# A change to a kernel

A Trainium2 kernel in Tile. Each change is traced through the code before it is run; then its result is given, and at the end why.

## The inputs

From the reference program:

~~~python
D_MODEL = 1024
BATCH = 1
SEQ = 256
DEPTH = 2
GRID_W = 64
EPS = 1e-6
NA_HEADS = 8
NA_HEAD_DIM = 64
NA_WIN_R = 8
NA_WIN_C = 16
NA_QCOLS = 16
NA_KCOLS = 2 * NA_WIN_C
GLA_HEADS = 4
GLA_DK = 64
GLA_DV = 128
GLA_GATE_RANK = 16
GLA_GATE_TAU = 16.0
GLA_CHUNK = 64
MLA_HEADS = 4
MLA_Q_RANK = 256
MLA_KV_RANK = 256
MLA_NOPE = 128
MLA_ROPE = 64
MLA_V = 128
MLA_QBLOCK = 128
ROPE_THETA = 10000.0
D_FF = 2816
N_BRANCH = 3
NA_W = NA_HEADS * NA_HEAD_DIM
GLA_QK_W = GLA_HEADS * GLA_DK
GLA_V_W = GLA_HEADS * GLA_DV
MLA_QK_HEAD = MLA_NOPE + MLA_ROPE
MLA_V_W = MLA_HEADS * MLA_V
IN_SPLITS = (NA_W, NA_W, NA_W,
             GLA_QK_W, GLA_QK_W, GLA_V_W, GLA_V_W, GLA_GATE_RANK, GLA_GATE_RANK,
             MLA_Q_RANK, MLA_KV_RANK, MLA_ROPE,
             N_BRANCH * D_MODEL)
D_IN = 6752
HEAD_DIM = 64
D_MIX = D_MODEL
FOX_HEADS = D_MIX // (4 * HEAD_DIM)
FOX_WIDTH = FOX_HEADS * HEAD_DIM
CONV_CH = D_MIX // 4
CONV_TAPS = 31
NSA_HEADS = D_MIX // (2 * HEAD_DIM)
def setup_inputs(seed=0):
    out = dict(first_inputs(seed))
    for name, value in second_inputs(seed + 1).items():
        if name != "x":
            out[name + "_2"] = value
    return out
def setup_inputs(seed=0):
    import zlib
    import numpy as np
    out = dict(_drawn_inputs(seed))
    spreads = {}
    factors = {'na_q_norm': 7.321,
     'na_k_norm': 7.357,
     'na_rpb': 3.915,
     'gla_gf_bias': 3.577,
     'gla_gb_bias': 3.606,
     'mla_cq_norm': 8.0,
     'mla_ckv_norm': 8.0,
     'mla_q_norm': 8.0,
     'mla_k_norm': 8.0,
     'norm_g_2': 6.583,
     'conv_b_2': 6.529,
     'conv_ln_g_2': 8.0,
     'conv_ln_b_2': 8.0,
     'cmp_pe_k_2': 8.0,
     'cmp_pe_v_2': 4.428,
     'final_g_2': 7.493,
     'gla_gb_up': 2.815}
    for name, (base, spread) in spreads.items():
        noise = np.random.default_rng([zlib.crc32(name.encode()), seed]).standard_normal(out[name].shape)
        drawn = base * np.exp(spread * noise) if base else spread * noise
        out[name] = jnp.asarray(drawn.astype(out[name].dtype))
    for name, factor in factors.items():
        out[name] = (out[name] * factor).astype(out[name].dtype)
    return out
~~~

## The kernel

This version passes the check below. Parts that the changes do not touch are left out, as marked.

~~~python
from contextlib import ExitStack
import numpy as np
import concourse.bass as bass
import concourse.tile as tile
from concourse import mybir
from concourse.masks import make_identity
F32 = mybir.dt.float32
F32R = mybir.dt.float32r
BF16 = mybir.dt.bfloat16
U32 = mybir.dt.uint32
AF = mybir.ActivationFunctionType
OP = mybir.AluOpType
AX = mybir.AxisListType
P = 128
T = 256
D = 1024
KD = 8
FF = 2816
NF = 22
W2CUT = ((0, 7), (7, 7), (14, 8))
# ... lines 21 to 27 stand in the diff
        self.at, self.parts, self.n = {}, [], 0
    def add(self, name, a):
        a = np.asarray(a, np.float32).reshape(P, -1)
        self.at[name] = (self.n, self.n + a.shape[1])
        self.parts.append(a)
        self.n += a.shape[1]
# ... lines 34 to 94 left out
def lay(I):
    I = {k: np.asarray(v) for k, v in I.items()}
    A = {}
    A["x"] = I["x"][0].T.reshape(KD, P, T).transpose(1, 0, 2)
    f13, f2 = [], []
    for l in range(2):
        for f in ("ffn1", "ffn2"):
            w = np.stack([I[f + "_w1"][l].reshape(KD, P, NF, P), I[f + "_w3"][l].reshape(KD, P, NF, P)])
            f13.append(w.transpose(3, 0, 2, 1, 4).reshape(2 * NF, P, KD * P))
            w = I[f + "_w2"][l].reshape(NF, P, KD, P)
            f2.append(w.transpose(2, 1, 0, 3).reshape(KD, P, FF))
    A["f13"], A["f2"] = np.stack(f13), np.stack(f2)
    def aform(w, per):
        n = w.shape[1]
        return w.reshape(KD // per, per, P, n).transpose(0, 2, 1, 3).reshape(KD // per, P, per * n)
# ... lines 110 to 115 left out
    for l in range(2):
# ... lines 117 to 127 left out
        mG.append(bform(col(12), 1).reshape(3, KD, P, 1024))
# ... lines 129 to 195 left out
def fl(a):
    n = len(a.shape)
    return a if n == 2 else a.rearrange("p a b -> p (a b)" if n == 3 else "p a b c -> p (a b c)")
def cut(a, n):
    return a.rearrange("p (n d) -> p n d", n=n)
def wide(a, n):
    return a.unsqueeze(2).broadcast_to([a.shape[0], a.shape[1], n])
def over(a, n):
    return a.unsqueeze(1).broadcast_to([a.shape[0], n, a.shape[1]])
def tok(tb):
    return slice(tb * P, (tb + 1) * P)
class Kernel:
    LOOK = 2
    def __init__(s, es, tc, i, names, dump=None):
        s.tc, s.nc, s.i, s.names, s.dump = tc, tc.nc, i, names, dump or (lambda *a: None)
        s.V, s.A, s.G, s.T = tc.nc.vector, tc.nc.scalar, tc.nc.gpsimd, tc.nc.tensor
        s.cp = es.enter_context(tc.tile_pool(name="cp", bufs=1))
        s.wp = es.enter_context(tc.tile_pool(name="wp", bufs=2))
        s.kp = es.enter_context(tc.tile_pool(name="kp", bufs=2))
        s.pd = es.enter_context(tc.tile_pool(name="pd", bufs=3, space=bass.MemoryType.PSUM))
        s.pa = es.enter_context(tc.tile_pool(name="pa", bufs=5, space=bass.MemoryType.PSUM))
        s.tasks, s.now, s.todo = [], 0, []
    def C(s, name, shape, dt=F32):
        return s.cp.tile(shape, dt, tag=name, name=name)
    def W(s, tag, shape, dt=F32, bufs=2):
        return s.kp.tile(shape, dt, tag=tag, name=tag, bufs=bufs)
    def K2(s, name, shape, dt=F32):
        return s.kp.tile(shape, dt, tag="k2", name=name, bufs=12)
    def B4(s, name, shape, dt=F32):
        return s.kp.tile(shape, dt, tag="b4", name=name, bufs=13)
# ... lines 226 to 233 left out
    def stream(s, slabs):
        s.slabs, s.loaded, s.ready, s.pos = slabs, [], [], 0
# ... lines 236 to 248 left out
    def convert(s, n=1):
# ... lines 250 to 264 left out
        if n > 1:
            s.todo += [lambda f=f, p=p: f(*p) for p in parts for f in (high, low)]
        else:
            s.todo += [lambda f=f: [f(*p) for p in parts] for f in (high, low)]
        s.ready.append((H, L))
    def flush(s):
        while s.todo:
            s.todo.pop(0)()
    def start(s, g, load):
# ... lines 274 to 281 left out
        for k in range(KD):
            s.xn(k, g())
            if k in (0, 3):
                s.todo.pop(0)()
                s.todo.pop(0)()
        s.convert(2)
        s.flush()
    def take(s, ahead=True):
        s.flush()
        r = s.ready.pop(0)
# ... lines 292 to 297 left out
    def spawn(s, gen, delay=2):
        t = [s.now + delay, gen]
        s.tasks.append(t)
        return t
    def tick(s):
        s.now += 1
        if s.todo:
            s.todo.pop(0)()
        for t in list(s.tasks):
            if t[0] <= s.now and t in s.tasks:
                s.step(t)
    def step(s, t):
        d = next(t[1], None)
        if d is None:
            s.tasks.remove(t)
        else:
            t[0] = s.now + d
    def begin(s, gen):
        t = s.spawn(gen)
        s.step(t)
        return t
    def busy(s, ts):
        return any(t in s.tasks for t in ts)
    def need(s, ts):
        while s.busy(ts):
            s.tick()
    def mm3(s, out, lh, ll, rh, rl, start, stop):
        s.T.matmul(out, lh, rh, start=start, stop=False)
        s.T.matmul(out, lh, rl, start=False, stop=False)
# ... lines 327 to 330 left out
    def rs(s, out, ss, n):
        s.G.tensor_scalar(out, ss, 1.0 / n, EPS, OP.mult, OP.add)
        s.G.tensor_tensor(out, out, s.mhalf[:, : out.shape[-1]], OP.pow)
# ... lines 334 to 342 left out
    def xss(s, k):
        if k == 0:
            s.ss = s.W("ss", [P, T], bufs=1)
            s.G.tensor_tensor(s.ss, s.xT[:, k], s.xT[:, k], OP.mult)
        else:
            q = s.W("sq256", [P, T])
            s.G.tensor_tensor(q, s.xT[:, k], s.xT[:, k], OP.mult)
            s.G.tensor_tensor(s.ss, s.ss, q, OP.add)
    def stats(s, delay=3):
        ss = s.ss
        m, rb = s.m, s.rb = s.W("m", [P, 2]), s.W("rb", [P, T])
        def run():
            p = s.S()
            for tb in range(2):
                s.T.matmul(p[:, tb:tb + 1], ss[:, tok(tb)], s.ones[:, :1], start=True, stop=True)
            yield 1
            ms = s.W("ms", [P, 2])
            s.V.tensor_scalar(ms, p[:, :2], 1.0 / D, EPS, OP.mult, OP.add)
            s.G.tensor_tensor(m, ms, s.mhalf[:, :2], OP.pow)
            yield 1
            dg = s.W("dg", [P, 2, P], bufs=1)
            for tb in range(2):
                s.V.tensor_scalar(dg[:, tb], s.ident, m[:, tb:tb + 1], None, OP.mult)
            yield 1
            p = s.S()
            for tb in range(2):
                s.T.matmul(p[:, tok(tb)], s.ones, dg[:, tb], start=True, stop=True)
            yield 1
            s.A.activation(rb, p[:, :T], AF.Copy)
        s.stat = s.spawn(run(), delay)
        return s.stat
    def group(s, cols, per, evac):
        ps = [s.D(), s.D()]
        for k0 in range(0, KD, per):
            H, L = s.take()
            for tb in range(2):
                o, t = ps[tb][:, :cols], tok(tb)
                for kk in range(per):
                    k, c = k0 + kk, slice(kk * cols, (kk + 1) * cols)
                    s.T.matmul(o, s.xh[:, k, t], H[:, c], start=(k == 0), stop=False)
                    s.T.matmul(o, s.xh[:, k, t], L[:, c], start=False, stop=False)
# ... lines 384 to 390 stand in the diff
            a = slice((at * nk + k) * P, (at * nk + k + 1) * P)
            s.mm3(out, H[:, a], L[:, a], xh(k), xl(k), k == 0, k == nk - 1)
            if k % 4 == 3:
                s.tick()
    def col2(s, late=False):
        p = s.D()
        if not late:
            for c in range(2):
                s.col(p[:, c * T:(c + 1) * T], KD, lambda k: s.xh[:, k], lambda k: s.xl[:, k])
            return p
        ws = [s.take(), s.take(False)]
        for ks in (range(6), range(6, KD)):
            for c, (H, L) in enumerate(ws):
                for k in ks:
                    a = tok(k)
                    s.mm3(p[:, c * T:(c + 1) * T], H[:, a], L[:, a], s.xh[:, k], s.xl[:, k], c + k == 0, c * k == KD - 1)
# ... lines 407 to 410 left out
    def out_proj(s, scale, nextg, first, wait=lambda: None):
        ps = [s.D(), s.D(), s.D(), s.S()]
        for half in (first, 1 - first):
            if half != first:
                wait()
            for j in range(4):
# ... lines 417 to 424 left out
                if j < 3:
                    x = fl(s.xT[:, 2 * j:2 * j + 2])
# ... lines 427 to 434 left out
    def after(s, f, a, b):
# ... lines 436 to 439 left out
        s.begin(run())
    def ffn(s, nextg, delay=3, late=True):
# ... lines 442 to 444 left out
        def gated(f, p):
            while s.busy([s.stat]):
# ... lines 447 to 454 left out
        for f in range(NF):
            s.begin(gated(f, s.col2(late and f == 0)))
        for m in range(KD):
# ... lines 458 to 467 left out
            s.V.scalar_tensor_tensor(s.xT[:, m], t, 0.5, s.xT[:, m], OP.mult, OP.add)
            nextg(m)
    def na_norm(s, g):
        def ev(ps):
            z, sq = ([s.K2(a, [P, 512]) for _ in range(2)] for a in ("z", "sq"))
# ... lines 473 to 482 stand in the diff
            yield 4
            for tb in range(2):
                s.V.tensor_tensor(cut(z[tb], 8), cut(z[tb], 8), wide(r[:, 8 * tb:8 * tb + 8], 64), OP.mult)
            yield 2
            pt = [s.trans(z[tb], 4) for tb in range(2)]
# ... lines 488 to 490 left out
        return ev
    def na_k(s, l):
# ... lines 493 to 495 left out
            s.A.activation(s.kbd[0:64, :, 0, tok(tb)], pt[0:64], AF.Copy, scale=gk[0:64])
            s.V.tensor_scalar(s.kbd[64:128, :, 1, tok(tb)], pt[64:128], gk[64:128], None, OP.mult)
        return s.group(512, 2, s.na_norm(g))
    def na_q(s, l):
        s.na_qT = s.B4("na_qT", [P, 4, T])
        def g(tb, pt):
            s.A.activation(s.na_qT[:, :, tok(tb)], pt, AF.Copy)
        return s.group(512, 2, s.na_norm(g))
    def scaled(s, dst):
# ... lines 505 to 512 stand in the diff
        s.nc.gpsimd.dma_start(bias.rearrange("p h r c -> p (h r c)"), s.i["rpb"][l, pair])
        for h in range(2):
            s.G.tensor_tensor(bias[:, h], bias[:, h], over(s.c("window"), 6), OP.add)
        return bias
    def heads_t(s, Ps):
# ... lines 518 to 531 left out
        s.A.activation(ts[0][:, :w], pts[0][:, :w], AF.Copy)
        s.V.tensor_copy(ts[1][:, :w], pts[1][:, :w])
        return ts
    def na_pair(s, l, pair, bias, y):
        ps = [s.S(), s.S()]
        for tb in range(2):
# ... lines 538 to 544 stand in the diff
        yield 1
        o = s.S()
        for kb in range(2):
            for h in range(2):
                hd = 2 * pair + h
                s.T.matmul(o[h * 64:(h + 1) * 64, :T], s.na_v[:, kb, hd * 64:(hd + 1) * 64], PT[h][:, kb * T:(kb + 1) * T], start=(kb == 0), stop=(kb == 1))
        yield 2
        s.split(y[0][:, pair], y[1][:, pair], o[:, :T])
    def weights(s, ps, ws, bias, gates=None, act=False):
        sts, es, scs = [], [], []
        for tb in range(2):
# ... lines 556 to 561 left out
        for tb in range(2):
# ... lines 563 to 567 left out
        yield from s.normalise(es, sts, ws, gates, act)
        return es
    def normalise(s, es, sts, ws, gates=None, act=False):
        for tb in range(2):
# ... lines 572 to 576 left out
        for tb in range(2):
# ... lines 578 to 583 left out
    def plain_weights(s, ps):
        es, sts = [], [s.W("st", [P, 4], bufs=8) for _ in range(2)]
        for tb in range(2):
            s.V.tensor_reduce(sts[tb][:, :2], cut(ps[tb], 2), AX.X, OP.max, negate=True)
        yield 1
        for tb in range(2):
# ... lines 590 to 594 left out
        yield from s.normalise(es, sts, (T, T))
        return es
    def mla_c(s, l):
        s.cTh, s.cTl = s.B4("cTh", [P, 4, T], F32R), s.B4("cTl", [P, 4, T], F32R)
        def ev(ps):
            z, sq = ([s.K2(a, [P, 512]) for _ in range(2)] for a in ("z", "sq"))
            ss, r = s.W("ss16", [P, 16]), s.W("r16", [P, 16])
            for tb in range(2):
                s.A.activation(z[tb], ps[tb], AF.Copy, scale=s.m[:, tb:tb + 1])
# ... lines 604 to 609 stand in the diff
                s.V.tensor_tensor(cut(z[tb], 2), cut(z[tb], 2), wide(r[:, 2 * tb:2 * tb + 2], T), OP.mult)
            yield 2
            pt = [s.trans(z[tb], 4) for tb in range(2)]
            yield 2
            for tb in range(2):
                s.split(s.cTh[:, :, tok(tb)], s.cTl[:, :, tok(tb)], cut(pt[tb], 4))
        return s.group(512, 2, ev)
    def misc(s, l):
        p = s.D()
# ... lines 619 to 630 stand in the diff
        s.tab = {}
        for nm in ("k", "q"):
            g = s.p1("m%sr" % nm)
            if nm == "k":
                g2 = s.W("mkr2", [P, 64], bufs=1)
                s.G.tensor_scalar(g2, g, sc, None, OP.mult)
                g = g2
            C, Sn = s.W("tabC" + nm, [P, 2, 64], bufs=1), s.W("tabS" + nm, [P, 2, 64], bufs=1)
            lo, hi = slice(0, 32), slice(32, 64)
            s.G.tensor_tensor(C[:, :, lo], co, over(g[:, lo], 2), OP.mult)
            s.G.tensor_tensor(C[:, :, hi], co, over(g[:, hi], 2), OP.mult)
            s.G.tensor_tensor(Sn[:, :, lo], si, over(g[:, hi], 2), OP.mult)
            s.G.tensor_scalar(Sn[:, :, lo], Sn[:, :, lo], -1.0, None, OP.mult)
            s.G.tensor_tensor(Sn[:, :, hi], si, over(g[:, lo], 2), OP.mult)
            s.tab[nm] = (C, Sn)
        s.mgk = s.W("mgk", [P, 1])
        s.V.tensor_scalar(s.mgk, s.p1("mq"), s.p1("mk"), sc, OP.mult, OP.mult)
    def mla_kr(s, l):
        s.mla_tables(l)
        s.krs, s.kro = s.W("krs", [P, 2]), s.W("kro", [P, 2, 64], bufs=1)
        pk = s.S()
        for tb in range(2):
            s.T.transpose(pk[:, tb * 64:(tb + 1) * 64], s.misc_sb[64:128, tok(tb)], s.ident[64:128, 64:128])
        yield 2
        kr = s.W("kr", [P, 2, 64], bufs=1)
        s.A.activation(fl(kr), pk[:, :P], AF.Copy)
# ... lines 657 to 663 stand in the diff
        s.mla_v = s.B4("mla_v", [P, 2, 512])
        r = []
        def up(ps, n, k0):
            H, L = s.take()
            for tb in range(2):
# ... lines 669 to 674 left out
        def r_ev(pr):
            s.A.activation(fl(zr), pr, AF.Copy)
            yield 2
            s.A.activation(fl(sr), fl(zr), AF.Square)
        def q_ev(tb, pn):
            z, sq = s.K2("z", [P, 4, P]), s.K2("sq", [P, 4, P])
            s.A.activation(fl(z), pn, AF.Copy)
            yield 2
            s.A.activation(sq, z, AF.Square)
            yield 2
            ss, r4 = s.W("ss8", [P, 8], bufs=4), s.W("r4", [P, 4], bufs=4)
            s.V.tensor_reduce(ss[:, :4], sq, AX.X, OP.add)
            s.V.tensor_reduce(ss[:, 4:], cut(sr[:, tb], 4), AX.X, OP.add)
# ... lines 688 to 697 stand in the diff
            yield 2
            s.A.activation(s.qnT[:, :, tok(tb)], cut(pt, 4), AF.Copy)
            s.A.activation(s.qrT[:, :, tok(tb)], cut(pu[:, :T], 2), AF.Copy)
        def k_ev(tb, pn):
            z, sq = s.K2("z", [P, 4, P]), s.K2("sq", [P, 4, P])
            s.A.activation(fl(z), pn, AF.Copy)
# ... lines 704 to 706 left out
            ss, r4 = s.W("ss8", [P, 8], bufs=4), s.W("r4", [P, 4], bufs=4)
            s.V.tensor_reduce(ss[:, :4], sq, AX.X, OP.add)
            s.V.tensor_scalar(ss[:, :4], ss[:, :4], s.krs[:, tb:tb + 1], None, OP.add)
            s.rs(r4, ss[:, :4], 192)
            ro = s.K2("ro", [P, 4, 64])
            s.G.tensor_tensor(ro, s.kro[:, tb:tb + 1].broadcast_to([P, 4, 64]), wide(r4, 64), OP.mult)
            yield 2
            s.V.tensor_tensor(z, z, wide(r4, P), OP.mult)
            yield 2
            pt, pu = s.trans(fl(z), 4), s.trans(fl(ro), 2)
# ... lines 717 to 724 left out
        s.begin(r_ev(pr))
        ps = [s.D(), s.D()]
        up(ps, 512, 0)
        for tb in range(2):
            r.append(s.begin(q_ev(tb, ps[tb])))
        ps = [s.D(), s.D()]
        up(ps, 512, 2)
        for tb in range(2):
            s.V.tensor_copy(s.mla_v[:, tb], ps[tb])
        ps = [s.D(), s.D()]
        up(ps, 512, 2)
        for tb in range(2):
            r.append(s.begin(k_ev(tb, ps[tb])))
        return r
    def mla_pair(s, l, pair, y):
        ps = [s.S(), s.S()]
        for tb in range(2):
            s.T.matmul(ps[tb], s.qrT[:, pair, tok(tb)], fl(s.rbd[:, pair]), start=True, stop=False)
            for h in range(2):
                hd = 2 * pair + h
# ... lines 745 to 751 stand in the diff
        yield 1
        o = s.S()
        for h in range(2):
            for kb in range(2):
                s.T.matmul(o[:, h * T:(h + 1) * T], s.mla_v[:, kb, tok(2 * pair + h)], PT[h][:, kb * T:(kb + 1) * T], start=(kb == 0), stop=(kb == 1))
        yield 2
        a = slice(2 * pair, 2 * pair + 2)
        s.split(fl(y[0][:, a]), fl(y[1][:, a]), o)
    def gla_qk(s, l):
        s.qd, s.kd = s.B4("qd", [P, 2, 4, 2, 64]), s.B4("kd", [P, 2, 4, 2, 64])
        m8 = s.W("m8", [P, 2])
        s.V.tensor_scalar(m8, s.m, 0.125, None, OP.mult)
        def qk(ps):
            for tb in range(2):
# ... lines 766 to 773 stand in the diff
        def r(ps):
# ... lines 775 to 781 stand in the diff
            for tb in range(2):
                s.V.scalar_tensor_tensor(s.sg[:, tb], h[tb], 1.0, z[tb], OP.add, OP.mult)
        s.group(512, 2, s.scaled(s.gv))
        return s.group(512, 2, r)
    def gla_decay(s, l):
        g = s.gdec = s.B4("g", [P, 2, 4, 2, 64])
        gf = g.rearrange("p b h r d -> p b (h r d)")
        ps = [s.S(), s.S()]
        for tb in range(2):
            s.T.matmul(ps[tb], s.misc_sb[:, tok(tb)], s.big[:, :512], start=True, stop=True)
        yield 2
        u, a = ([s.K2(n, [P, 512]) for _ in range(2)] for n in ("u", "a"))
        for tb in range(2):
# ... lines 795 to 798 left out
        for tb in range(2):
            s.A.activation(a[tb], a[tb], AF.Exp)
            yield 1
        for tb in range(2):
            s.A.activation(a[tb], a[tb], AF.Ln, bias=s.one)
            yield 2
        for tb in range(2):
            s.V.scalar_tensor_tensor(gf[:, tb], u[tb], 0.0, a[tb], OP.min, OP.subtract)
    def gla(s, l, y, group):
# ... lines 808 to 811 left out
        def decays(tb):
# ... lines 813 to 828 left out
            s.G.tensor_tensor(fr(kend), fr(s.kd), ec, OP.mult)
            pq, pk = s.trans(fr(s.qd), 4), s.trans(fr(s.kd), 4)
            yield 2
            s.V.tensor_tensor(fl(qe[:, tb]), pq, E, OP.mult)
            s.V.tensor_tensor(fl(ke[:, tb]), pk, En, OP.mult)
        d = []
        for tb in range(2):
            d.append(s.begin(decays(tb)))
            yield 4
        while s.busy(d):
            yield 2
        st = [s.B4("gst", [P, 2, 4, P]) for _ in range(2)]
        S = lambda h: st[h // 2][:, h % 2]
        for x in st:
            s.G.memset(x[0:64, :, 0], 0.0)
            s.G.memset(x[64:128, :, 3], 0.0)
        f, b = slice(0, 64), slice(64, 128)
        def states(hp):
            U = [s.S(), s.S()]
            for h in range(2):
                for c in range(4):
                    half, tb, hh = c % 2, c // 2, 2 * hp + h
                    r = (f, b)[half]
                    s.T.matmul(U[half][:, tok(h * 2 + tb)], kend[r, tb, hh].rearrange("p r d -> p (r d)"), s.gv[r, tb, tok(hh)], start=True, stop=True)
# ... lines 853 to 863 left out
        def intra(tb):
# ... lines 865 to 869 left out
            s.V.copy_predicated(s.at[:, tb], over(s.msk[:, :P], 4), cut(pf, 4))
            s.V.copy_predicated(s.at[:, tb], over(s.msk[:, P:], 4), cut(pb, 4))
        d = []
        for x in (states(0), intra(0), states(1), intra(1)):
            d.append(s.begin(x))
            yield 2
        while s.busy(d):
            yield 2
        def result(tb):
            o = s.S()
            for h in range(4):
                s.T.matmul(o[:, tok(h)], s.at[:, tb, h], s.gv[:, tb, tok(h)], start=True, stop=False)
# ... lines 882 to 889 left out
            ss, r4 = s.W("ss8", [P, 8], bufs=4), s.W("r4", [P, 4], bufs=4)
            s.V.tensor_reduce(ss[:, :4], cut(sq, 4), AX.X, OP.add)
            s.rs(r4, ss[:, :4], 128)
            yield 2
            s.V.tensor_tensor(cut(n, 4), cut(t, 4), wide(r4, P), OP.mult)
# ... lines 895 to 898 left out
        for tb in range(2):
            group.append(s.begin(result(tb)))
            yield 2
    def gates(s):
# ... lines 903 to 905 left out
        s.V.tensor_tensor(cut(z, 2), cut(p, 2), over(s.rb, 2), OP.mult)
        s.A.activation(h, z, AF.Tanh, scale=0.5)
        return h
    def branch(s, b, y, tasks):
        for half in range(2):
            gs = [s.gates(), s.gates()]
            s.need(tasks)
            for c2 in range(2):
# ... lines 914 to 922 left out
                if b == 1:
                    s.G.tensor_tensor(mx, mx, t, OP.add)
                else:
                    s.V.tensor_tensor(mx, mx, t, OP.add)
                    a = slice(2 * c2, 2 * c2 + 2)
                    s.begin(s.split_late(fl(s.mh[half][:, a]), fl(s.ml[half][:, a]), mx))
# ... lines 929 to 933 left out
    def mix(s, l, nextg):
        s.big = s.W("big", [P, 1024], bufs=1)
        s.nc.gpsimd.dma_start(s.big, s.i["up"][l])
        s.stats()
        tc_ = s.mla_c(l)
        s.misc(l)
        tk = s.spawn(s.mla_kr(l))
        s.na_v = s.B4("na_v", [P, 2, 512])
        s.group(512, 2, s.scaled(s.na_v))
        s.need([tc_, tk])
        up = s.mla_up(l)
        t_g = s.spawn(s.gla_decay(l), 4)
        y_mla, y_na, y_gla = [], [], []
        g_mla, g_na, g_gla = [], [], []
        ready = []
# ... lines 949 to 954 stand in the diff
                yield 4
            while "na" not in ready or s.busy(na):
                yield 2
            y_na.extend(s.Y())
            b = s.na_bias(l, 0)
            for p in range(4):
                g_na.append(s.begin(s.na_pair(l, p, b, y_na)))
# ... lines 962 to 964 left out
            while "g" not in ready or s.busy([t_g]):
# ... lines 966 to 970 left out
        lt = s.spawn(launch())
# ... lines 972 to 974 left out
        ready.append("na")
        s.need([s.gla_vr(l)])
        ready.append("g")
        s.mixed = [s.B4("mixed", [P, 1024]) for _ in range(2)]
        s.branch(0, y_mla, g_mla)
        s.branch(1, y_na, g_na)
        s.mh = [s.B4("mh", [P, 4, T], F32R) for _ in range(2)]
        s.ml = [s.B4("ml", [P, 4, T], F32R) for _ in range(2)]
        s.branch(2, y_gla, Live(lambda: [lt] + g_gla))
        s.out_proj(0.5, nextg, 0)
    def silu2(s, out):
        p = s.col2()
        z, h = s.K2("z", [P, 512]), s.K2("th", [P, 512])
        def run():
            s.V.tensor_tensor(cut(z, 2), cut(p, 2), over(s.rb, 2), OP.mult)
            s.A.activation(h, z, AF.Tanh, scale=0.5)
            yield 2
            s.V.scalar_tensor_tensor(out, h, 1.0, z, OP.add, OP.mult)
        return s.begin(run())
    def glu(s, l):
        pa, pb = s.col2(), s.col2()
        z, h, a = (s.K2(n, [P, 512]) for n in ("z", "th", "a"))
        s.cwh = s.W("cwh", [P, 62], bufs=1)
        s.G.tensor_scalar(s.cwh, s.p2("cw"), 0.5, None, OP.mult)
        s.V.tensor_tensor(cut(z, 2), cut(pb, 2), over(s.rb, 2), OP.mult)
# ... lines 1000 to 1006 stand in the diff
            y, w = s.ypad[:, c, t:t + T], s.cwh[:, c * 31 + t:c * 31 + t + 1]
            if t == 0:
# ... lines 1009 to 1015 stand in the diff
        for tb in range(2):
            for c in range(2):
                s.T.transpose(pt[:, tok(2 * tb + c)], acc[:, c, tok(tb)], s.ident)
        yield 2
        yn = s.K2("yn", [P, 512])
        mv, r = s.W("mv", [P, 2, 2]), s.W("lnr", [P, 2])
        bs = s.W("bs", [P, 2, s.nc.vector.BN_STATS_DIM])
        ch = lambda a, j: a[:, j * T:(j + 1) * T]
        for tb in range(2):
            s.V.bn_stats(bs[:, tb], ch(pt, tb))
            s.V.bn_aggr(mv[:, tb], bs[:, tb])
        s.G.tensor_scalar(r, mv[:, :, 1], EPS, None, OP.add)
        s.G.tensor_tensor(r, r, s.mhalf[:, :2], OP.pow)
        for tb in range(2):
            s.V.tensor_scalar(ch(yn, tb), ch(pt, tb), mv[:, tb, 0:1], r[:, tb:tb + 1], OP.subtract, OP.mult)
        yield 2
        pt = s.D()
        for tb in range(2):
            for c in range(2):
                s.T.transpose(pt[:, tok(2 * c + tb)], yn[:, tok(2 * tb + c)], s.ident)
        yield 2
        z, h = s.K2("z", [P, 512]), s.K2("th", [P, 512])
        for c in range(2):
            s.A.activation(ch(z, c), ch(pt, c), AF.Identity, scale=s.p2("lg")[:, c:c + 1], bias=s.p2("lb")[:, c:c + 1])
        s.A.activation(h, z, AF.Tanh, scale=0.5)
        yield 2
        s.V.scalar_tensor_tensor(z, h, 1.0, z, OP.add, OP.mult)
        s.cvh, s.cvl = s.K2("cvh", [P, 2, T], F32R), s.K2("cvl", [P, 2, T], F32R)
        s.split(fl(s.cvh), fl(s.cvl), z)
    def conv_out(s, l):
# ... lines 1046 to 1050 left out
        s.V.scalar_tensor_tensor(y, p, 0.25, fl(s.cg), OP.mult, OP.mult)
        s.split(fl(s.mh[0][:, 2:4]), fl(s.ml[0][:, 2:4]), y)
    def rope2(s, x, n, co, si, w=P):
        t, u = s.W("r2t", [P, 8, 16]), s.W("r2u", [P, 8, 16])
        b = lambda a: over(a[:w], n)
        s.G.tensor_tensor(t[:w, :n], x[:, :, 0:16], b(co), OP.mult)
        s.G.tensor_tensor(u[:w, :n, 0:8], x[:, :, 8:16], b(si[:, 0:8]), OP.mult)
        s.G.tensor_tensor(u[:w, :n, 8:16], x[:, :, 0:8], b(si[:, 8:16]), OP.mult)
        s.G.tensor_tensor(x[:, :, 0:16], t[:w, :n], u[:w, :n], OP.add)
    def cs2(s, tb):
        return tuple(s.c(a)[:, tb * 16:(tb + 1) * 16] for a in ("cos2", "sin2"))
    def nsa_k(s, l):
        s.lf, s.gs, u = s.W("lf", [P, 2, 4]), s.W("gs", [P, 2, 24]), s.W("fu", [P, 2, 4])
        def ev(ps):
            ks = []
            for tb in range(2):
                m = s.m[:, tb:tb + 1]
                k = s.K2("nk", [P, 4, 64])
                s.A.activation(fl(k), ps[tb][:, :T], AF.Copy, scale=m)
                s.V.scalar_tensor_tensor(u[:, tb], ps[tb][:, 256:260], m, s.p2("foxb"), OP.mult, OP.add)
# ... lines 1071 to 1076 stand in the diff
            k2 = []
            for tb in range(2):
                k = s.K2("nk2", [P, 4, 2, 64])
                s.V.tensor_copy(k, ks[tb].unsqueeze(2).broadcast_to([P, 4, 2, 64]))
                k2.append(fl(k))
            a = s.W("lfa", [P, 8])
            s.V.scalar_tensor_tensor(a, fl(u), -1.0, fl(u), OP.mult, OP.min)
# ... lines 1084 to 1086 left out
            s.V.scalar_tensor_tensor(fl(s.lf), fl(u), 0.0, a, OP.min, OP.subtract)
# ... lines 1088 to 1093 left out
        return s.group(284, 2, ev)
    def nsa_q(s, l):
        m8 = s.W("m8", [P, 2])
        s.V.tensor_scalar(m8, s.m, 0.125, None, OP.mult)
        s.nqT = s.B4("nqT", [P, 4, T])
        def ev(ps):
            q = [s.K2("nq", [P, 8, 64]) for _ in range(2)]
# ... lines 1101 to 1107 stand in the diff
                s.A.activation(s.nqT[:, :, tok(tb)], cut(pt[tb], 4), AF.Copy)
        return s.group(512, 2, ev)
    def cmp_in(s, l):
        p = s.col2()
        kv = s.K2("z", [P, 2, T])
        b = s.B4("x2", [P, 2, 512])
        s.x2 = [b[:, j] for j in range(2)]
        def run():
            while s.busy([s.stat]):
                yield 2
            s.V.tensor_tensor(kv, cut(p, 2), over(s.rb, 2), OP.mult)
            yield 2
            for j, nm in enumerate("kv"):
                x2 = s.x2[j][:, :480].rearrange("p (g n o) -> p g n o", g=2, n=15)
                s.G.memset(s.x2[j][:, 480:], 0.0)
                pe = cut(s.p2("pe" + nm), 2)
                for g in range(2):
                    r = slice(g * 64, (g + 1) * 64)
                    for h in range(2):
                        s.V.tensor_tensor(x2[h * 64:(h + 1) * 64, g], kv[r, j, 16 * h:16 * h + 240].rearrange("p (n o) -> p n o", n=15), over(pe[r, h], 15), OP.add)
                yield 2
        return s.begin(run())
    def cmp_hidden(s, l):
# ... lines 1131 to 1163 left out
        for c in range(2):
            for g in range(2):
                s.V.tensor_copy(s.hTd[:, c, g, :, 0:15], over(hg[:, c, g], 4))
# ... lines 1167 to 1173 left out
        s.G.tensor_copy(k2[:30], kc[:30].broadcast_to([30, 2, 64]))
        o = s.S()
        for g in range(2):
            for c in range(2):
                s.T.matmul(o[:, g * 64:(g + 1) * 64], fl(s.hTd[:, c, g]), w2[:, c, 64:], start=(c == 0), stop=(c == 1))
        yield 2
        s.vbd = s.M2("vbd", [P, 2, 4, 64])
        for g in range(2):
            s.V.tensor_tensor(s.vbd[:, g], over(o[:, g * 64:(g + 1) * 64], 4), cut(s.big[:, 256:512], 4), OP.mult)
        o = s.S()
        s.T.transpose(o[:, :30], fl(k2[:30]), s.ident[:30, :30])
# ... lines 1185 to 1189 left out
    def cmp_heads(s, tb):
        ps = s.S()
        for pair in range(4):
            s.T.matmul(ps[:, pair * 64:(pair + 1) * 64], s.nqT[:, pair, tok(tb)], s.kcz[:, pair // 2], start=True, stop=True)
        yield 2
        c = lambda nm: over(cut(s.c(nm), 2)[:, tb], 8)
# ... lines 1196 to 1199 left out
        s.G.tensor_tensor(s3, s3, wide(st[:, 0], 32), OP.subtract)
        yield 2
        s.A.activation(sc, sc, AF.Exp)
        s.G.tensor_tensor(s3, s3, c("cmpmul"), OP.mult)
# ... lines 1204 to 1208 left out
        s.V.tensor_tensor(s3, s3, wide(st[:, 1], 32), OP.mult)
# ... lines 1210 to 1213 left out
    def fox_qk(s, l):
        s.fqT = s.M2("fqT", [P, 2, T])
        p = s.col2()
        s.V.scalar_tensor_tensor(s.fqT, cut(p, 2), 0.125, over(s.rb, 2), OP.mult, OP.mult)
        p = cut(s.col2(), 2)
        for h in range(2):
            r = slice(h * 64, (h + 1) * 64)
            s.V.tensor_tensor(s.rbd[r, :, h], p[r], over(s.rb[r], 2), OP.mult)
    def fox_bias(s, l):
# ... lines 1223 to 1229 left out
        s.G.tensor_copy(lb, s.lf.unsqueeze(3).broadcast_to([P, 2, 4, P]))
        yield 4
        cq = s.W("cq", [P, 2, 4])
        s.V.tensor_copy(fl(cq), pq[:, :8])
        for hp in range(2):
            pc = s.S()
            for h in range(2):
                hh, o = 2 * hp + h, h * T
                s.T.matmul(pc[:, o:o + T], lb[:, 0, hh], cum[:, 0], start=True, stop=False)
                s.T.matmul(pc[:, o + P:o + T], lb[:, 1, hh], cum[:, 1, P:T], start=False, stop=True)
            yield 2
            for h in range(2):
                hh, o = 2 * hp + h, h * T
                s.V.scalar_tensor_tensor(s.fb0[:, hh], pc[:, o:o + P], cq[:, 0, hh:hh + 1], s.c("causal")[:, P:T], OP.subtract, OP.add)
                s.V.scalar_tensor_tensor(s.fb1[:, hh], pc[:, o:o + T], cq[:, 1, hh:hh + 1], s.c("causal"), OP.subtract, OP.add)
# ... lines 1245 to 1253 left out
    def fox_pair(s, l, pair):
        ws = (P, T)
        ps = [s.S(), s.S()]
        for tb in range(2):
            s.T.matmul(ps[tb][:, :2 * ws[tb]], s.fqT[:, pair, tok(tb)], s.rbd[:, pair, :, :ws[tb]], start=True, stop=True)
        yield 2
        es = yield from s.weights(ps, ws, lambda tb, h: (s.fb1 if tb else s.fb0)[:, 2 * pair + h], act=True)
        yield 1
        pts = s.causal_t(es)
        yield 1
        ts = s.evac_t(pts, 384)
        yield 1
        y = s.S()
        for kb in range(2):
            for h in range(2):
                hd = 2 * pair + h
                s.T.matmul(y[h * 64:(h + 1) * 64, kb * P:T], s.nv[:, kb, hd * 64:(hd + 1) * 64], ts[h][:, kb * T:kb * P + T], start=(kb == 0), stop=(kb == 1))
        yield 2
        z = s.K2("z", [P, T])
        s.V.scalar_tensor_tensor(z, y[:, :T], 0.5, s.fg[:, pair], OP.mult, OP.mult)
        s.split(s.mh[0][:, pair], s.ml[0][:, pair], z)
    def nsa_pair(s, l, pair, br, kept):
        g, ws = pair // 2, (P, T)
        ps = [s.S(), s.S()]
        for tb in range(2):
            s.T.matmul(ps[tb][:, :2 * ws[tb]], s.nqT[:, pair, tok(tb)], s.kbd[:, 2 * br + g, :, :ws[tb]], start=True, stop=True)
        yield 2
        gates = [cut(s.gs[:, tb], 8)[:, 2 * pair:2 * pair + 2, 1 + br] for tb in range(2)]
        es = yield from s.weights(ps, ws, lambda tb, h: s.c("causal")[:, P - tb * P:], gates, True)
        yield 1
        pts = s.causal_t(es)
        yield 1
        kept[(pair, br)] = s.evac_t(pts, 384, br == 0)
        yield 1
        if br == 0:
            return
        while len(s.pc) < 2 or s.busy(s.pc):
            yield 2
        y = s.S()
        a = (pair % 2) * P
        s.T.matmul(y[:, :T], s.vbd[:, g].rearrange("p h d -> p (h d)")[:, a:a + P], s.pcT[:, g], start=True, stop=False)
        for b in range(2):
            ts = kept.pop((pair, b))
            for kb in range(2):
                for h in range(2):
                    v = s.nv[:, kb, 256 + b * P + g * 64:256 + b * P + (g + 1) * 64]
                    s.T.matmul(y[h * 64:(h + 1) * 64, kb * P:T], v, ts[h][:, kb * T:kb * P + T], start=False, stop=(b + kb == 2))
        yield 2
        z = s.K2("z", [P, T])
        s.V.scalar_tensor_tensor(z, y[:, :T], 0.5, s.ng[:, pair], OP.mult, OP.mult)
        s.split(s.mh[1][:, pair], s.ml[1][:, pair], z)
    def hybrid(s, l, nextg):
        s.big = s.W("big", [P, 1024], bufs=1)
# ... lines 1307 to 1321 stand in the diff
            b = s.begin(s.fox_bias(l))
            while s.busy([t_q]):
                yield 1
            for br in range(2):
                for pair in range(4):
                    nsa.append(s.begin(s.nsa_pair(l, pair, br, kept)))
                    yield STAGGER
                while "fox" not in ready or s.busy([b]):
                    yield 1
                for pair in range(2 if br == 0 else 0):
                    fox.append(s.begin(s.fox_pair(l, pair)))
                    yield STAGGER
        def compressed():
            while s.busy([t_q, t_c]):
                yield 1
            for tb in range(2):
                s.pc.append(s.begin(s.cmp_heads(tb)))
                yield STAGGER
        lt = s.spawn(launch())
        s.spawn(compressed())
        s.fox_qk(l)
        ready.append("fox")
        s.fg, s.cg = s.M2("fg", [P, 2, T]), s.M2("cg", [P, 2, T])
        s.silu2(fl(s.fg))
        s.nv = s.B4("nv", [P, 2, 512])
        s.group(512, 2, s.scaled(s.nv))
        s.ng = s.B4("ng", [P, 4, T])
        tc_ = s.silu2(fl(s.cg))
        s.silu2(fl(s.ng[:, 0:2]))
        s.need([tv, tc_])
        s.conv_out(l)
        s.silu2(fl(s.ng[:, 2:4]))
        while len(fox) < 2 or s.busy(fox):
            s.tick()
        s.dump("oc", l, s.mh[1], s.ml[1])
        s.out_proj(1.0, nextg, 0, lambda: s.need(Live(lambda: [lt] + nsa)))
    def final(s, out):
        sq = s.K2("sqf", [P, 2, T])
        s.A.activation(fl(sq), fl(s.xT[:, 6:8]), AF.Square)
        p = s.S()
        parts = (s.ss, sq[:, 0], sq[:, 1])
        for tb in range(2):
            for j, a in enumerate(parts):
                s.T.matmul(p[:, tb:tb + 1], a[:, tok(tb)], s.ones[:, :1], start=(j == 0), stop=(j == 2))
        for k in range(KD):
# ... lines 1367 to 1369 left out
        s.G.tensor_tensor(m, m, s.mhalf[:, :2], OP.pow)
        dg = s.W("dg", [P, 2, P], bufs=1)
        for tb in range(2):
            s.V.tensor_scalar(dg[:, tb], s.ident, m[:, tb:tb + 1], None, OP.mult)
        p = s.S()
        for tb in range(2):
            s.T.matmul(p[:, tok(tb)], s.ones, dg[:, tb], start=True, stop=True)
        for j in range(4):
            a = slice(2 * j, 2 * j + 2)
            o = s.K2("o", [P, 2, T])
            s.V.tensor_tensor(o, s.xT[:, a], over(p[:, :T], 2), OP.mult)
# ... lines 1381 to 1386 left out
def setup(s):
    nc, i = s.nc, s.i
    s.xT = s.C("xT", [P, KD, T])
    s.xh, s.xl = s.C("xh", [P, KD, T], F32R), s.C("xl", [P, KD, T], F32R)
    s.ident = s.C("ident", [P, P])
    make_identity(nc, s.ident)
    s.ones = s.C("ones", [P, P])
    nc.gpsimd.memset(s.ones, 1.0)
    s.one = s.ones[:, :1]
    s.mhalf = s.C("mhalf", [P, 16])
    nc.gpsimd.memset(s.mhalf, -0.5)
    s.A.activation(s.W("ms", [P, 2]), s.mhalf[:, :2], AF.Copy)
def setup_late(s):
    nc, i = s.nc, s.i
    cst = s.C("cst", [P, i["cst"].shape[1]])
    s.c = lambda n: cst[:, s.names["_cst"][n][0]:s.names["_cst"][n][1]]
    s.msk = s.C("msk", [P, 2 * P], U32)
    s.kbd = s.C("kbd", [P, 4, 2, T])
    s.rbd = s.C("rbd", [P, 2, 2, T])
    s.zero = s.C("zero", [P, 1084])
    s.at = s.zero[:, :1024].rearrange("p (b h t) -> p b h t", b=2, h=4)
    s.kcz = s.C("kcz", [P, 2, 64])
# ... lines 1409 to 1417 left out
def emit(tc, i, out, names, dump=None, stop=None, first=True):
    with ExitStack() as es:
# ... lines 1420 to 1430 left out
        add = lambda src, cols, gain=None: slabs.append((src, cols, gain))
        def ffn_slabs(j):
            for f in range(2 * NF):
                add(i["f13"][j, f], 1024)
            for m in range(KD):
                for k, n in W2CUT:
                    add(i["f2"][j, m][:, k * P:(k + n) * P], n * P)
        for l in range(2 if first else 0):
            ffn_slabs(2 * l)
            group = lambda g: [add(i["mA"][l, g, h], 1024) for h in range(4)]
            gain = lambda n, l=l: (lambda: [col(0, l, n)[:, k:k + 1] for k in range(2)])
            group(0)
            add(i["mM"][l], 1024)
            group(3)
# ... lines 1445 to 1448 left out
            for g in (1, 4, 2, 5, 6):
                group(g)
            for b in range(3):
                G = lambda h: [add(i["mG"][l, (2, 0, 1)[b], 4 * h + j], 1024) for j in range(4)]
                for h in range(2):
                    G(h)
# ... lines 1455 to 1483 left out
        if first:
            next(late)
            s.spawn(late, 8)
# ... lines 1487 to 1520 left out
OUT = (P, KD, T)
def final(r):
    return r.transpose(1, 0, 2).reshape(D, T).T.reshape(1, T, D)
def kernel(**inputs):
    import concourse.bacc as bacc
    from concourse.bass_utils import run_bass_kernel_spmd
# ... lines 1527 to 1537 left out
~~~

## The check

Each version is built for the chip and then run in the instruction-level simulator with its race detector on. The run must end, and the outputs must be finite and agree with the reference within bounds. A version can fail by a data race, a semaphore race, a deadlock, NaN or inf, wrong values, a read of memory that it has not written, or a refusal by the build. The simulator fills memory that was never written with NaN and refuses most reads of bytes that still belong to an earlier tile. Tile gives a tile its slot at its first write; tiles of one tag take their slots in the order in which the code first writes them, while other ready work may be reordered; a deadlock over slots is found when the kernel is built. The race detector takes semaphore waits and drains, with what follows from them, as order. Queue order serves between TensorE's matmuls and transposes, except in the row-tile case below; on another engine it does not order a compute instruction's write after an earlier compute instruction's read, whatever the distance. It also counts as data races, when nothing orders them, two engines on one PSUM bank and 32-partition quadrant, reads included; two matmuls from different row tiles of one tiling mode into one bank and quadrant; and two Pool instructions in which different Q7 cores both read or both write the same 16 partitions, the cores being counted from each operand's start partition. A wait on an engine's compute instruction covers its earlier compute instructions. Most reads of SBUF or PSUM bytes last written under another tensor's name are refused, padding included.

## Change 1, to the kernel above

~~~diff
--- before.py
+++ after.py
@@ -21,7 +21,6 @@
 EPS = 1e-6
 NEG = -1e30
 BIG = 3e38
-CONV = 2
 STAGGER = 3
 class Pack:
     def __init__(self):
@@ -384,7 +383,9 @@
                     s.T.matmul(o, s.xl[:, k, t], H[:, c], start=False, stop=(k == KD - 1))
                 if cols > 300 or tb:
                     s.tick()
-        return s.begin(evac(ps))
+                if k == KD - 1 and not tb:
+                    ev = s.begin(evac(ps))
+        return ev
     def col(s, out, nk, xh, xl, slab=None, at=0):
         H, L = slab or s.take()
         for k in range(nk):
@@ -473,10 +474,10 @@
             ss, r = s.W("ss16", [P, 16]), s.W("r16", [P, 16])
             for tb in range(2):
                 s.A.activation(z[tb], ps[tb], AF.Copy, scale=s.m[:, tb:tb + 1])
-            yield 2
+                yield 1
             for tb in range(2):
                 s.A.activation(sq[tb], z[tb], AF.Square)
-            yield 2
+                yield 1
             for tb in range(2):
                 s.V.tensor_reduce(ss[:, 8 * tb:8 * tb + 8], cut(sq[tb], 8), AX.X, OP.add)
             s.rs(r, ss, 64)
@@ -505,8 +506,7 @@
         def ev(ps):
             for tb in range(2):
                 s.A.activation(dst[:, tb], ps[tb], AF.Copy, scale=s.m[:, tb:tb + 1])
-            return
-            yield
+                yield 1
         return ev
     def na_bias(s, l, pair):
         bias = s.W("nab", [P, 768]).rearrange("p (h r c) -> p h r c", h=2, r=6)
@@ -538,7 +538,7 @@
             s.T.matmul(ps[tb], s.na_qT[:, pair, tok(tb)], fl(s.kbd[:, pair]), start=True, stop=True)
         yield 2
         Ps = yield from s.weights(ps, (T, T), lambda tb, h: fl(bias[:, h, 2 - 2 * tb:6 - 2 * tb]))
-        yield 1
+        yield 2
         pts = s.heads_t(Ps)
         yield 1
         PT = s.evac_t(pts)
@@ -604,6 +604,7 @@
                 for j in range(2):
                     a = slice(j * T, (j + 1) * T)
                     s.A.activation(sq[tb][:, a], z[tb][:, a], AF.Square, accum_out=ss[:, 2 * tb + j:2 * tb + j + 1])
+                yield 1
             s.rs(r[:, :4], ss[:, :4], T)
             yield 2
             for tb in range(2):
@@ -619,12 +620,12 @@
         s.col(p[:, :T], KD, lambda k: s.xh[:, k], lambda k: s.xl[:, k])
         s.misc_sb = s.W("misc", [P, T], bufs=1)
         s.V.tensor_tensor(s.misc_sb, p[:, :T], s.rb, OP.mult)
-    def rope(s, out, x, n, C, Sn, tb):
+    def rope(s, e, out, x, n, C, Sn, tb):
         t, u = s.K2("rot", [P, 4, 64]), s.K2("rot2", [P, 4, 64])
-        s.G.tensor_tensor(t[:, :n], x, over(C[:, tb], n), OP.mult)
-        s.G.tensor_tensor(u[:, :n, 0:32], x[:, :, 32:64], over(Sn[:, tb, 0:32], n), OP.mult)
-        s.G.tensor_tensor(u[:, :n, 32:64], x[:, :, 0:32], over(Sn[:, tb, 32:64], n), OP.mult)
-        s.G.tensor_tensor(out, t[:, :n], u[:, :n], OP.add)
+        e.tensor_tensor(t[:, :n], x, over(C[:, tb], n), OP.mult)
+        e.tensor_tensor(u[:, :n, 0:32], x[:, :, 32:64], over(Sn[:, tb, 0:32], n), OP.mult)
+        e.tensor_tensor(u[:, :n, 32:64], x[:, :, 0:32], over(Sn[:, tb, 32:64], n), OP.mult)
+        e.tensor_tensor(out, t[:, :n], u[:, :n], OP.add)
     def mla_tables(s, l):
         co, si = cut(s.c("cos1"), 2), cut(s.c("sin1"), 2)
         sc = 192.0 ** -0.5
@@ -657,7 +658,7 @@
         for tb in range(2):
             sr = s.K2("sr", [P, 64])
             s.A.activation(sr, kr[:, tb], AF.Square, accum_out=s.krs[:, tb:tb + 1])
-            s.rope(s.kro[:, tb:tb + 1], kr[:, tb:tb + 1], 1, *s.tab["k"], tb)
+            s.rope(s.G, s.kro[:, tb:tb + 1], kr[:, tb:tb + 1], 1, *s.tab["k"], tb)
     def mla_up(s, l):
         s.qnT, s.knT = s.B4("qnT", [P, 4, T]), s.B4("knT", [P, 4, T])
         s.qrT = s.M2("qrT", [P, 2, T])
@@ -688,10 +689,10 @@
             s.V.tensor_tensor(ss[:, :4], ss[:, :4], ss[:, 4:], OP.add)
             s.rs(r4, ss[:, :4], 192)
             z4 = cut(zr[:, tb], 4)
-            s.G.tensor_tensor(z4, z4, wide(r4, 64), OP.mult)
+            yield 2
+            s.V.tensor_tensor(z4, z4, wide(r4, 64), OP.mult)
             ro = z4
-            s.rope(ro, z4, 4, *s.tab["q"], tb)
-            yield 2
+            s.rope(s.V, ro, z4, 4, *s.tab["q"], tb)
             s.V.tensor_tensor(z, z, wide(r4, P), OP.mult)
             yield 2
             pt, pu = s.trans(fl(z), 4), s.trans(fl(ro), 2)
@@ -745,7 +746,7 @@
                 s.T.matmul(ps[tb][:, h * T:(h + 1) * T], s.qnT[:, hd, tok(tb)], s.knT[:, hd], start=False, stop=(h == 1))
         yield 2
         Ps = yield from s.plain_weights(ps)
-        yield 1
+        yield 2
         pts = s.heads_t(Ps)
         yield 1
         PT = s.evac_t(pts)
@@ -766,8 +767,7 @@
                 q = ps[tb].rearrange("p (a h d) -> p a h d", a=2, h=4).unsqueeze(3).broadcast_to([P, 2, 4, 2, 64])
                 s.A.activation(s.qd[:, tb], q[:, 0], AF.Copy, scale=m8[:, tb:tb + 1])
                 s.V.tensor_scalar(s.kd[:, tb], q[:, 1], s.m[:, tb:tb + 1], None, OP.mult)
-            return
-            yield
+                yield 1
         s.group(512, 2, qk)
     def gla_vr(s, l):
         s.gv, s.sg = s.B4("gv", [P, 2, 512]), s.B4("sg", [P, 2, 512])
@@ -775,7 +775,7 @@
             z, h = ([s.K2(a, [P, 512]) for _ in range(2)] for a in ("z", "th"))
             for tb in range(2):
                 s.A.activation(z[tb], ps[tb], AF.Copy, scale=s.m[:, tb:tb + 1])
-            yield 2
+                yield 1
             for tb in range(2):
                 s.A.activation(h[tb], z[tb], AF.Tanh, scale=0.5)
             yield 2
@@ -949,6 +949,7 @@
         def launch():
             while s.busy(up):
                 yield 2
+            yield 2
             y_mla.extend(s.Y())
             for p in range(2):
                 g_mla.append(s.begin(s.mla_pair(l, p, y_mla)))
@@ -1000,7 +1001,7 @@
         s.A.activation(h, z, AF.Tanh, scale=0.5)
         s.V.tensor_tensor(cut(a, 2), cut(pa, 2), over(s.rb, 2), OP.mult)
         s.V.scalar_tensor_tensor(s.ypad[:, :, 30:], cut(h, 2), 1.0, cut(a, 2), OP.add, OP.mult)
-    def conv(s, l):
+    def conv(s, l, nsa):
         acc = cut(s.W("nab", [P, 768])[:, :512], 2)
         for j in range(62):
             t, c = j // 2, j % 2
@@ -1009,7 +1010,7 @@
                 s.V.tensor_scalar(acc[:, c], y, w, s.p2("cb")[:, c:c + 1], OP.mult, OP.add)
             else:
                 s.V.scalar_tensor_tensor(acc[:, c], y, w, acc[:, c], OP.mult, OP.add)
-            if j % CONV == CONV - 1:
+            if j % 2 or not nsa:
                 yield 1
         yield 2
         pt = s.D()
@@ -1071,6 +1072,7 @@
                 s.V.tensor_scalar(s.gs[:, tb], ps[tb][:, 260:284], m, None, OP.mult)
                 s.rope2(k, 4, *s.cs2(tb))
                 ks.append(k)
+                yield 1
             s.A.activation(fl(s.gs), fl(s.gs), AF.Tanh, scale=0.5)
             s.V.tensor_scalar(fl(s.gs), fl(s.gs), 0.5, 0.5, OP.mult, OP.add)
             yield 2
@@ -1101,7 +1103,8 @@
             for tb in range(2):
                 s.A.activation(fl(q[tb]), ps[tb], AF.Copy, scale=m8[:, tb:tb + 1])
                 s.rope2(q[tb], 8, *s.cs2(tb))
-            yield 4
+                yield 1
+            yield 2
             pt = [s.trans(fl(q[tb]), 4) for tb in range(2)]
             yield 2
             for tb in range(2):
@@ -1307,15 +1310,15 @@
         s.nc.gpsimd.dma_start(s.big, s.i["w2"][l])
         s.stats()
         t_k = s.nsa_k(l)
+        s.pc, nsa, fox, ready, kept = [], [], [], [], {}
         s.glu(l)
-        tv = s.spawn(s.conv(l))
+        tv = s.spawn(s.conv(l, nsa))
         ti = s.cmp_in(l)
         s.need([ti])
         t_c = s.begin(s.cmp_hidden(l))
         t_q = s.nsa_q(l)
         s.mh = [s.B4("mh", [P, 4, T], F32R) for _ in range(2)]
         s.ml = [s.B4("ml", [P, 4, T], F32R) for _ in range(2)]
-        s.pc, nsa, fox, ready, kept = [], [], [], [], {}
         def launch():
             while s.busy([t_k]):
                 yield 1
~~~

### Trace

1. The diff in order.
 - `CONV` goes; `conv` now takes `nsa` and tests `j % 2 or not nsa`.
 - `group` begins the evacuation after the last `tb=0` products instead of after both (PSUM tag of `s.D()`, 3 buffers).
 - `na_norm`, `scaled`, `mla_c`, `gla_qk`, `gla_vr`, `nsa_k` and `nsa_q` get a `yield 1` per token block.
 - `na_pair` and `mla_pair` yield 2 instead of 1 before `heads_t`.
 - `rope` takes an engine; `q_ev` uses VectorE and yields before it instead of after.
 - `launch` in `mix` gets an extra `yield 2`.
 - `s.pc, nsa, fox, ready, kept` are created before `glu`.

2. `group`, trip structure. With `per=2`, `k0` is 0, 2, 4, 6. In each trip `tb` is 0 then 1, and after the inner `kk` loop `k` is `k0 + 1`. `k == KD - 1 and not tb` is true only at `k0=6, tb=0`, so `ev` is bound exactly once before `return ev`. At that point `ps[0]` has its stop matmul traced, while `ps[1]` still lacks the products of k=6 and k=7.

3. Can an evacuation read `ps[1]` before its last matmuls are traced? `begin` spawns and steps at once. The first step runs up to the first `yield 1`, which sets `t[0] = s.now + 1`. The `tb=1` matmuls follow with no tick in between, then `if cols > 300 or tb: s.tick()` raises `now` by one, and the second step reads `ps[1]`. Every evacuation printed has that yield inside the `tb` loop before touching `ps[1]`: `na_norm`, `scaled`, `gla_qk`, `gla_vr`, `nsa_k`, `nsa_q`. In `mla_c` the yield sits after the `for j` loop, inside the `tb` loop. The accumulations are complete by trace order.

4. Does a caller read `scaled`'s destination too early, now that the generator is unfinished at `begin`? The tick at `tb=1` inside `group` runs the second activation before `group` returns. So `na_v`, `gv` and `nv` are both halves written before any later line is traced.

5. Is `s.m` written when the evacuation's first step reads it? `stats` makes the tile with `s.W("m", [P, 2])` and spawns `run()` with `delay=3`. With `now = N` at the call:
 - tick N+3: the two matmuls into `p`, then `yield 1`;
 - tick N+4: `ms`, then `s.G.tensor_tensor(m, ms, ...)`, the only printed write of `m`;
 - ticks N+5, N+6, N+7: `dg`, the ones matmul, `rb`.

6. In `mix`, `s.stats()` is followed by `s.mla_c(l)`, which is `group(512, 2, ev)`. As 512 > 300, each `tb` ticks: six ticks for k0 = 0, 2, 4, and a seventh after `k0=6, tb=0`, before the new `begin`. `m` was traced at the fourth. That read is ordered after its write.

7. In `hybrid`, `s.stats()` is followed directly by `t_k = s.nsa_k(l)`, whose group is `s.group(284, 2, ev)`. Here 284 > 300 is false, so only `tb=1` ticks.
 - k0=0: N+1.
 - k0=2: N+2.
 - k0=4: N+3, which runs only the statistics matmuls.
 - k0=6, tb=0: no tick; then `s.begin(evac(ps))` at now = N+3.
 The first step runs `m = s.m[:, tb:tb + 1]`, then `s.A.activation(fl(k), ps[tb][:, :T], AF.Copy, scale=m)`, the `foxb` operation with scalar `m`, and the `gs` operation with scalar `m`. The write of `m` is traced only at N+4, in the tick after the `tb=1` matmuls. In the old code `begin` came after that fourth tick, so the margin there was exactly zero and this hunk removes it.

8. Could something else tick, or order the read? `take` calls `s.flush()`, which pops `todo` entries and does not tick; lines 292 to 297 of it are left out, but its printed lines and `flush` show no tick. `nsa_k`'s `ev` has no `while s.busy([s.stat])` guard of the kind `gated` and `cmp_in` have before the first read. Dependencies follow trace order, so the read of `m` precedes its producer and gets no wait on it; at best the write is made to follow the read. `s.m` was rebound to the fresh tile when `stats` was called, so it is not the earlier block's statistic under the old name either.

9. What does the read meet? `m` has no earlier write, hence no slot given by a first write. Its bytes are either another tile's (an earlier `m` of that tag) or never written. That is a read of memory nobody wrote under that name, whether the build or the simulator speaks first. The Trainium skill does not say how such a read is reported.

10. `rope` on VectorE: `t`, `u`, `C`, `Sn` and `z4` are SBUF tiles on all 128 partitions from partition 0, and each `tensor_tensor` has matching shapes `[P,4,64]` or `[P,4,32]`. The VectorE skill page asks two SBUF inputs to start in one quadrant; all start at 0. `u` is fully written in its two halves before the add, and Tile adds the waits, so the in-place `ro = z4` is ordered.

11. `q_ev` moves `yield 2` ahead of the multiply; `r4` is written by `s.rs` before it, and `z` is still scaled before `trans`. This stays in order.

12. `conv`: until `nsa` is non-empty it yields after each `j`, and afterwards on odd `j`. Taps of each `c` still accumulate in order. `nsa` now exists before `s.glu(l)`, and `launch` and `compressed` close over the same lists, so moving the line leaves no unbound name.

13. The extra yields in `na_pair`, `mla_pair` and `launch` only delay tracing. The `K2` rotation of 12 slots shifts with them; its whole order depends on left-out lines and shows no closed cycle here.

14. Weighing: the early `begin` is sound for every 512-column group but, for the 284-column group of `nsa_k`, it traces reads of `s.m` one tick before the write. This depends on the fixed tick count, not on a schedule, and outranks the slot question of step 13. The forecast is a refused read of an unwritten tile, first met in `nsa_k`.

Verdict before the run: it reads memory that it has not written, or goes out of bounds (chance of passing: 6 in 100).

### Result

The version read memory that it had not written, or went out of bounds.

~~~text
RuntimeError: Attempt to read data for sbuf tensor m_15186 (id: 2127) accessed memory that's potentially conflicting with
  - m_9964 (line 220, 
~~~

## Trying a fix

Step 7 found it. The tensor being read, `m_15186` (id 2127), is the new block's `s.m`, not yet written; the bytes still belong to the earlier `m_9964`. Line 220 is the `return` of `W` once `CONV` is gone. `nsa_k` must start its reads one tick later.

~~~diff
--- before.py
+++ after.py
@@ -1064,4 +1064,5 @@
         s.lf, s.gs, u = s.W("lf", [P, 2, 4]), s.W("gs", [P, 2, 24]), s.W("fu", [P, 2, 4])
         def ev(ps):
+            yield 1
             ks = []
             for tb in range(2):
~~~

The first step now reads nothing. In tick N+4 the statistics task, spawned earlier, writes `m`, and the evacuation then reads it; block 1 follows at N+5. The four `s.D()` tiles fit three buffers: `ps[0]` is read before `group` returns, and `ps[1]` within the first column of `glu`. The remaining risk is a second fault that this early stop hid, such as a slot deadlock or a race in the other moved steps. Chance of passing: 76 in 100.

The patched version read memory that it had not written, or went out of bounds.

~~~text
RuntimeError: Attempt to read data for sbuf tensor ng_16266 (id: 2298) accessed memory that's potentially conflicting with
  - ml_12198 (line 224, 
~~~

### A second try, on top of the first

The first try's fault is gone and one it hid now shows. `ng_16266` is `s.ng`; line 224, the `return` of `B4`, belongs to the earlier `ml_12198`, whose bytes lie under an unwritten part. `nsa_pair` reads `s.ng[:, pair]` with no wait for `silu2`. Columns 2 and 3 are written only after `s.need([tv, tc_])` and `conv_out`. `conv` used to yield 31 times in its 62 taps; with `j % 2 or not nsa` it also yields on each even tap until `nsa` fills. So `need` ticks longer, while the pairs keep advancing, and likely pair 2 or 3 reads first. A repair that does not rest on the tick count ties the read to the write: the slabs are taken in a fixed order, so `silu2` cannot simply move up. A guard ahead of `s.S()` holds no PSUM tile and keeps the new pace of `conv`.

~~~diff
--- before.py
+++ after.py
@@ -1292,4 +1292,6 @@
         if br == 0:
             return
+        while len(s.ngt) <= pair // 2 or s.busy([s.ngt[pair // 2]]):
+            yield 1
         while len(s.pc) < 2 or s.busy(s.pc):
             yield 2
@@ -1313,4 +1315,5 @@
         t_k = s.nsa_k(l)
         s.pc, nsa, fox, ready, kept = [], [], [], [], {}
+        s.ngt = []
         s.glu(l)
         tv = s.spawn(s.conv(l, nsa))
@@ -1352,8 +1355,8 @@
         s.ng = s.B4("ng", [P, 4, T])
         tc_ = s.silu2(fl(s.cg))
-        s.silu2(fl(s.ng[:, 0:2]))
+        s.ngt.append(s.silu2(fl(s.ng[:, 0:2])))
         s.need([tv, tc_])
         s.conv_out(l)
-        s.silu2(fl(s.ng[:, 2:4]))
+        s.ngt.append(s.silu2(fl(s.ng[:, 2:4])))
         while len(fox) < 2 or s.busy(fox):
             s.tick()
~~~

A pair now reads its half of `ng` only after the task that writes it has ended, whatever the tick count. No cycle of waits arises: the main line needs only `tv`, `tc_` and `fox` before `out_proj`, and both `silu2` calls stand ahead of it. The risk is that delayed pairs hold their `kept` tiles longer while the 12 `k2` slots rotate; a few ticks should fit, but left-out lines decide it. Chance of passing: 68 in 100.

The patched version passed the check.

The run confirms that both reads now follow their writes; the patched version was not run on a chip. The guard cures the second fault and keeps the pace of `conv`; it also holds back a pair's last matmuls, which do not read `ng`, so that no PSUM tile is held during the wait. The first patch, the added `yield 1`, still rests on the tick count. "needs only `tv`, `tc_` and `fox`" is false: `s.need([ti])` stands earlier, harmlessly. That `conv` set it off was likely, resting on left-out lines, and not run alone. `fox_pair` still reads `s.fg` unguarded.

## Why change 1 failed

The rule is in the check: most reads of bytes that still belong to an earlier tile are refused. A read traced before a tile's first write cannot be ordered after it. What protected `m` before the change was that `begin` came after the fourth tick; with the added yield, the statistics task stands before `ev` in `s.tasks` and writes `m` first.

The second fault falls under the same rule. Only the tick count kept the reads of `s.ng` behind `silu2`, so any change of pace could break it; a wait on the writing task does not depend on that count.

A chip would be harmed by the first fault too: by the code the scale is whatever the slot held, here likely an older statistic (not run).

The trace in hindsight. Step 7 decided the first fault, and recounted it holds, as do the seven ticks of step 6. Step 9 left open whose bytes are read; the message settles it as an earlier `m`. Step 8 rested partly on the left-out lines of `take`; the result agrees that no tick hides there.

Step 12 checked the order of the taps and the names, but not that a later end of `conv` moves the writes of `ng` against the pairs. Step 13 weighed delayed tracing only as a question of slots; the patched version passed, so no closed cycle arose there. Step 4 checked `nv` against later lines, not against tasks run inside ticks; the patched version met no fault on `nv`.

To carry over. When an evacuation is begun earlier, or a task's pace changed, in a cooperative tick schedule, count the ticks for each column width up to the first read of every tile written by another task, here `m` with the 284-column group that ticks half as often, and `ng` behind `conv`; where the count is not fixed, wait on the writing task.
